# A change to a kernel

A Trainium2 kernel in Tile. Each change is traced through the code before it is run; then its result is given, and at the end why.

## The inputs

From the reference program:

~~~python
D_MODEL = 2048
BATCH = 1
SEQ = 512
DEPTH = 1
DEC_BATCH = 8
DEC_SEQ = 1
PAST_LEN = 4096
PAGE_SIZE = 128
MIX_WIDTH = D_MODEL
DN_WIDTH = MIX_WIDTH // 2
DN_HEADS = 8
DN_HEAD_DIM = DN_WIDTH // DN_HEADS
CONV_W = 4
CHUNK = 64
POOL_WIDTH = MIX_WIDTH - DN_WIDTH
POOL_WINDOWS = (2, 4, 8, 16)
N_POOL_GROUPS = len(POOL_WINDOWS)
POOL_GROUP = POOL_WIDTH // N_POOL_GROUPS
POOL_BUF = max(POOL_WINDOWS) - 1
D_FF = -(-8 * D_MODEL // (3 * 256)) * 256
IN_COLS = 4 * DN_WIDTH + 2 * DN_HEADS + POOL_WIDTH
EPS = 1e-6
kernel_name = "hymba_gdn_pool_decoder_step"
_drawn_inputs = setup_inputs
def setup_inputs(seed: int = 0) -> dict:
    key = jax.random.key(seed)
    ks = jax.random.split(key, 20)
    f32 = jnp.float32
    def nrm(k, shape, scale):
        return jax.random.normal(k, shape, f32) * scale
    x_prompt = nrm(ks[0], (BATCH, SEQ, D_MODEL), 1.0)
    x_sample = nrm(ks[1], (DEC_BATCH, DEC_SEQ, D_MODEL), 1.0)
    state_delta = nrm(ks[2], (DEPTH, DEC_BATCH, DN_HEADS, DN_HEAD_DIM, DN_HEAD_DIM), DN_HEAD_DIM ** -0.5)
    state_conv = nrm(ks[3], (DEPTH, DEC_BATCH, CONV_W - 1, 3 * DN_WIDTH), 1.0)
    state_pool = nrm(ks[4], (DEPTH, DEC_BATCH, POOL_BUF, POOL_WIDTH), 1.0)
    norm_mix = 1.0 + nrm(ks[5], (DEPTH, D_MODEL), 0.02)
    w_in = nrm(ks[6], (DEPTH, D_MODEL, IN_COLS), D_MODEL ** -0.5)
    conv_w = nrm(ks[7], (DEPTH, CONV_W, 3 * DN_WIDTH), CONV_W ** -0.5)
    a_log = jnp.log(jax.random.uniform(ks[8], (DEPTH, DN_HEADS), f32, 1.0, 16.0))
    dt = jnp.exp(jax.random.uniform(ks[9], (DEPTH, DN_HEADS), f32, math.log(1e-3), math.log(1e-1)))
    dt_bias = dt + jnp.log(-jnp.expm1(-dt))
    dn_norm = 1.0 + nrm(ks[10], (DEPTH, DN_HEAD_DIM), 0.02)
    w_pool = nrm(ks[11], (DEPTH, N_POOL_GROUPS, POOL_GROUP, POOL_GROUP), POOL_GROUP ** -0.5)
    pool_scale = 1.0 + nrm(ks[12], (DEPTH, POOL_WIDTH), 0.1)
    w_out = nrm(ks[13], (DEPTH, MIX_WIDTH, D_MODEL), (2 * DEPTH * MIX_WIDTH) ** -0.5)
    norm_ffn = 1.0 + nrm(ks[14], (DEPTH, D_MODEL), 0.02)
    w_gate_up = nrm(ks[15], (DEPTH, D_MODEL, 2 * D_FF), D_MODEL ** -0.5)
    w_down = nrm(ks[16], (DEPTH, D_FF, D_MODEL), (2 * DEPTH * D_FF) ** -0.5)
    norm_final = 1.0 + nrm(ks[17], (D_MODEL,), 0.02)
    return {"x_prompt": x_prompt, "x_sample": x_sample,
            "state_delta": state_delta, "state_conv": state_conv, "state_pool": state_pool,
            "norm_mix": norm_mix, "w_in": w_in, "conv_w": conv_w, "a_log": a_log,
            "dt_bias": dt_bias, "dn_norm": dn_norm, "w_pool": w_pool, "pool_scale": pool_scale,
            "w_out": w_out, "norm_ffn": norm_ffn, "w_gate_up": w_gate_up, "w_down": w_down,
            "norm_final": norm_final}
def setup_inputs(seed=0):
    import zlib
    import numpy as np
    out = dict(_drawn_inputs(seed))
    spreads = {}
    factors = {'dn_norm': 8.0, 'norm_ffn': 5.457, 'norm_final': 2.816}
    for name, (base, spread) in spreads.items():
        noise = np.random.default_rng([zlib.crc32(name.encode()), seed]).standard_normal(out[name].shape)
        drawn = base * np.exp(spread * noise) if base else spread * noise
        out[name] = __import__('jax').numpy.asarray(drawn.astype(out[name].dtype))
    for name, factor in factors.items():
        out[name] = (out[name] * factor).astype(out[name].dtype)
    return out
~~~

## The kernel

This version passes the check below. Parts that the changes do not touch are left out, as marked.

~~~python
from contextlib import ExitStack
import concourse.bass as bass
import concourse.tile as tile
from concourse import mybir
from concourse._compat import with_exitstack
from concourse.masks import make_identity
F32 = mybir.dt.float32
F32R = mybir.dt.float32r
I32 = mybir.dt.int32
AF = mybir.ActivationFunctionType
ALU = mybir.AluOpType
AX = mybir.AxisListType
PSUM = bass.MemoryType.PSUM
DRAM = bass.MemoryType.DRAM
P = 128
# ... lines 16 to 18 left out
SEQ = 512
NTOK = NB + SEQ
H = 8
NCH = 4
# ... lines 23 to 27 left out
HALF = NTOK // 2
FP = FT // 2
SIZES = (7, 7, 8)
HG = 8
BUFS = {
    "ext": 2, "y": 1, "ys": 1, "g3": 3, "junk": 1, "ss": 2, "rr": 2, "nb": 1, "u": 1, "tm": 2, "xt_": 1, "uu": 2,
    "qts": 1, "fq": 2, "aq": 1, "vs": 2, "bt": 2, "tq": 1, "R": 2, "W": 2, "S": 2, "so": 2, "ro": 2, "s0": 2, "s2": 1, "kd": 4, "st": 2,
}
SKEW = 3
# ... lines 37 to 43 stand in the diff
        self.now += 1
        for i, tasks in enumerate(self.tracks):
            self.wait[i] -= 1
            while tasks and self.wait[i] <= 0 and self.now >= tasks[0][1]:
                n = next(tasks[0][0], None)
                if n is None:
                    tasks.pop(0)
                else:
                    self.wait[i] = n
    def finish(self, track):
        while self.tracks[track]:
            self.step()
@with_exitstack
def decoder_kernel(ctx, tc, x_prompt, x_sample, state_delta, state_conv, state_pool, norm_mix, w_in,
# ... lines 58 to 61 left out
    te, act, dve, pool, sp = nc.tensor, nc.scalar, nc.vector, nc.gpsimd, nc.sync
    const = ctx.enter_context(tc.tile_pool(name="const", bufs=1))
    dram = ctx.enter_context(tc.tile_pool(name="dram", bufs=1, space=DRAM))
    ps_mm = ctx.enter_context(tc.tile_pool(name="ps_mm", bufs=3, space=PSUM))
    ps_dn = ctx.enter_context(tc.tile_pool(name="ps_dn", bufs=5, space=PSUM))
    wpl = ctx.enter_context(tc.tile_pool(name="wpl", bufs=3))
    xs_ = ExitStack()
    xpl = xs_.enter_context(tc.tile_pool(name="xpl", bufs=1))
    mpl = ctx.enter_context(tc.tile_pool(name="mpl", bufs=1, side="right"))
    c1s = ExitStack()
    c1 = c1s.enter_context(tc.tile_pool(name="c1", bufs=1, side="right"))
# ... lines 73 to 93 left out
    mixb = mpl.tile([P, 8, NTOK], F32, name="mixb")
    mix = [mixa[:, k, :] for k in range(8)] + [mixb[:, k, :] for k in range(8)]
# ... lines 96 to 100 left out
    weave = Weave()
    def granule(view, k0, n, mcols, parts=None):
# ... lines 103 to 106 left out
        def load(ks=slice(0, n)):
            sp.dma_start(raw[:, :f].rearrange("p (k c) -> p k c", k=n)[:, ks, :], view[:, k0 + ks.start:k0 + ks.stop, :])
        def cut(eng, r=slice(0, f)):
# ... lines 110 to 118 left out
        else:
            parts.append((load, cut))
        return (hi[:, :f].rearrange("p (k c) -> p k c", k=n),
                lo[:, :f].rearrange("p (k c) -> p k c", k=n))
    def weights(view, K, parts=None):
# ... lines 124 to 127 left out
        for n in sizes:
            hi, lo = granule(view, k0, n, P, parts)
            for j in range(n):
                out.append((hi[:, j, :], lo[:, j, :]))
# ... lines 132 to 141 left out
    def product(w, hi, lo, evict, skew=SKEW):
# ... lines 143 to 147 left out
        for i in range(K + skew):
# ... lines 149 to 152 left out
            if i >= skew:
                step(acc, w, hi, lo, 1, i - skew)
                if i < K + skew - 1:
                    weave.step()
        finish(1)
        weave.step()
    def split(hi, lo, src):
        act.copy(hi, src)
        dve.tensor_tensor(lo, src, hi.bitcast(F32), op=ALU.subtract)
    def part(hk, half, k0=0, k1=8):
        return (mixa, mixb)[hk][:, k0:k1, HALF * half:HALF * half + HALF]
    def subtract(dst, a, b):
        n = dst.shape[1]
        for r in (slice(0, n // 2), slice(n // 2, n)):
            dve.tensor_tensor(dst[:, r, :], a[:, r, :], b[:, r, :], op=ALU.subtract)
# ... lines 168 to 172 left out
    def pow_mhalf(out, src):
        n = src.shape[0]
        pool.tensor_tensor(out, src, mhalf[:n, :src.shape[1]], op=ALU.pow)
# ... lines 176 to 192 left out
        return prm[:, 112 + k:113 + k]
    def nfin(k):
        return prm[:, 128 + k:129 + k]
    def pscale(k):
        return prm[:, 144 + k:145 + k]
    dnw = prm[:, 152:153]
    pres = ExitStack()
    pre = pres.enter_context(tc.tile_pool(name="pre", bufs=1))
    ccs = pre.tile([P, NB, 24], F32, name="ccs")
# ... lines 202 to 211 stand in the diff
            normed_out(ccs[:, :, t], acc, 0, NB, 0)
        else:
            normed_out(ext[:, 3 + 256:3 + 512], acc, 264, NTOK, 264)
    with tc.tile_pool(name="ph0", bufs=2) as ph0, tc.high_priority(offset=10 * AHEAD), tc.manual_schedule():
        pr0 = ph0.tile([KT, P], F32, name="pr0", bufs=1)
        pr1 = ph0.tile([112, P], F32, name="pr1", bufs=1)
        pr2 = ph0.tile([32, P], F32, name="pr2", bufs=1)
        wba_raw = ph0.tile([P, KT, 16], F32, name="wba_raw", bufs=1)
        ss0 = ph0.tile([P, 10], F32, name="ss0", bufs=1)
        rs0 = ph0.tile([P, 8], F32, name="rs0", bufs=1)
        sel = ph0.tile([P, NB], F32, name="sel", bufs=1)
        xts = [ph0.tile([P, D if ti else P], F32, name=f"xt{ti}", bufs=1) for ti in range(5)]
        def span(ti):
            return slice(NB + P * (ti - 1), NB + P * ti) if ti else slice(0, NB)
        def square_sums(ti, eng, cols=slice(0, D), j=0):
            src, out = xts[ti][:, cols], ss0[:, 2 * ti + j:2 * ti + j + 1]
            sq = ph0.tile([P, D // 2], mybir.dt.bfloat16, name=f"sq{j}", bufs=1)[:, :src.shape[1]]
            if eng is act:
                act.activation(sq, src, AF.Square, accum_out=out)
            else:
                dve.scalar_tensor_tensor(sq, src, 1.0, src, op0=ALU.mult, op1=ALU.mult, accum_out=out)
# ... lines 233 to 247 left out
        class Block:
            def __init__(self, ci, j):
                self.ci, self.k = ci, 2 * j
                self.cols = slice(NB + 256 * ci, NB + 256 * ci + 256)
                self.raw = (mixa, mixb)[j // 4][:, self.k % 8:self.k % 8 + 2, self.cols]
                self.hi = xh[:, self.k:self.k + 2, self.cols]
                self.lo = xl[:, self.k:self.k + 2, self.cols]
            def turn(self, ts=(0, 1)):
                if 0 in ts:
                    self.pt = pst()
                for kk in range(2):
                    for t in ts:
                        c = 256 * kk + P * t
                        te.transpose(self.pt[:, c:c + P],
                                     xts[1 + 2 * self.ci + t][:, (self.k + kk) * P:(self.k + kk + 1) * P], ident)
# ... lines 263 to 275 left out
        def load_x(ti):
            sp.dma_start(xts[ti], x_prompt[0][P * (ti - 1):P * ti, :])
# ... lines 278 to 281 left out
        hi3, lo3 = (ph0.tile([P, HG * P], F32R, name=f"{x}3", bufs=1) for x in ("hi", "lo"))
# ... lines 283 to 286 left out
        parts[0][0](slice(0, 2))
        load_x(2)
        parts[0][0](slice(2, HG))
# ... lines 290 to 293 left out
        sp.dma_start(raw3.rearrange("p (k c) -> p k c", k=HG), win_view(1024 + P)[:, HG:2 * HG, :])
        sp.dma_start(wba_raw, w_in[0].rearrange("(k p) c -> p k c", p=P)[:, :, 4096:4112])
        sp.dma_start(pr1[96:112, :], norm_ffn[0].rearrange("(t p) -> t p", p=P))
        sp.dma_start(pr1[0:96, :], conv_w[0].rearrange("i (t p) -> (i t) p", p=P))
        sp.dma_start(pr2[0:16, :], norm_final.rearrange("(t p) -> t p", p=P))
        sp.dma_start(pr2[16:24, :], pool_scale[0].rearrange("(t p) -> t p", p=P))
        sp.dma_start(pr2[24:25, :], dn_norm[0:1, :])
        sp.dma_start(adt[:, 0:H], a_log[0:1, :].broadcast_to([P, H]))
        sp.dma_start(adt[:, H:2 * H], dt_bias[0:1, :].broadcast_to([P, H]))
# ... lines 303 to 309 left out
        half = slice(0, D // 2), slice(D // 2, D)
# ... lines 311 to 318 left out
        def spill(kg):
            m, r = (mixa, mixb)[kg // 2], slice(4 * (kg % 2), 4 * (kg % 2) + 4)
# ... lines 321 to 327 left out
        for i in range(4):
            B[i].turn((0,))
        for h in range(2):
            act.copy((mixa, mixb)[h][:, :, 0:NB],
                     ptp[:, P:2 * P].rearrange("p (b k) -> p k b", k=KT)[:, 8 * h:8 * h + 8, :])
        square_sums(0, act, slice(0, P))
        xms = ph0.tile([P, KT, NB], F32, name="xms", bufs=1)
        for h in range(2):
            r = slice(8 * h, 8 * h + 8)
            dve.tensor_tensor(xms[:, r, :], (mixa, mixb)[h][:, :, 0:NB],
                              prm[:, 96 + 8 * h:104 + 8 * h].rearrange("p (k o) -> p k o", o=1)
                              .broadcast_to([P, 8, NB]), op=ALU.mult)
        act.copy(xh[:, :, 0:NB], xms)
        sb = ph0.tile([P, P], F32, name="sb", bufs=1)
# ... lines 342 to 344 left out
        parts[0][1](act, slice(0, 2 * P))
        parts[0][1](dve, slice(0, 2 * P))
        dgs, pbs = {1: diagonal(1)}, {}
        for i in range(4):
            B[i].turn((1,))
# ... lines 350 to 352 left out
        parts[0][1](act, slice(2 * P, HG * P))
        B[0].low()
        for i in range(17):
# ... lines 356 to 367 left out
            if i == 0:
                parts[0][1](dve, slice(2 * P, HG * P))
# ... lines 370 to 380 left out
            if i in (1, 3):
                parts[1][1](dve, slice(2 * P * (i - 1), 2 * P * (i + 1)))
# ... lines 383 to 397 left out
            if i + 4 < 16:
                B[i + 4].turn()
# ... lines 400 to 431 left out
    with ExitStack() as p1:
        p1.enter_context(tc.manual_schedule(engines={mybir.EngineType.PE}))
        gt = p1.enter_context(tc.tile_pool(name="gt", bufs=1))
        d1 = p1.enter_context(tc.tile_pool(name="d1", bufs=1))
        def d1tile(tag, shape, name, dtype=F32):
            return (pre if tag == "ext" else d1).tile(shape, dtype, tag=tag, name=name, bufs=BUFS[tag])
        def scratch(*tags):
            width = {"nb": 1024, "u": 1024}
            tiles = [[d1tile(t, [P, width.get(t, SEQ)], "sc_" + t), 0] for t in tags]
            def take(n):
                for x in tiles:
                    if x[1] + n <= x[0].shape[1]:
# ... lines 444 to 452 left out
        gcr_d = dram.tile([H, SEQ], F32, name="gcr_d")
        def gates():
            take = scratch("aq", "g3")
            bas = d1tile("s0", [32, NTOK], "bas")
            for c0, c1 in CHUNKS:
                pa = pst()[:32, :c1 - c0]
                for k in range(KT):
                    te.matmul(pa, wba[:, k, :], xh[:, k, c0:c1], start=(k == 0), stop=False)
                    te.matmul(pa, wba[:, k, :], xl[:, k, c0:c1], start=False, stop=(k == KT - 1))
                    if k % 8 == 7:
                        yield 1
                normed_out(bas[:, c0:c1], pa, c0, c1, c0)
            yield 2
# ... lines 466 to 470 left out
            with tc.high_priority(offset=AHEAD):
# ... lines 472 to 475 left out
                bt = take(80).rearrange("p (c j) -> p c j", c=5)
                dve.tensor_tensor(bt, bt2[:, :, 0:16], bt2[:, :, 16:32], op=ALU.add)
                al, db = adt[:, 0:H], adt[:, H:2 * H]
                eb = take(5 * H).rearrange("p (c h) -> p c h", c=5)
                dve.tensor_scalar(eb, bt[:, :, 0:8], -80.0, None, op0=ALU.max)
# ... lines 481 to 489 left out
                dve.tensor_tensor(ax, bt[:, :, 8:16], db.rearrange("p (o h) -> p o h", o=1).broadcast_to([P, 5, H]),
# ... lines 491 to 504 left out
                dve.scalar_tensor_tensor(gtok, ax, -1.0, al.rearrange("p (o h) -> p o h", o=1).broadcast_to([P, 5, H]),
                                         op0=ALU.mult, op1=ALU.mult)
            yield 20
# ... lines 508 to 511 left out
            te.matmul(pg[:, 64:96], ones, g4, start=True, stop=True)
            v3 = lambda a: a.rearrange("p (c h) -> p c h", c=NCH)
            dve.tensor_copy(gcs, v3(pg[:, 0:32]))
            act.activation(negc, v3(pg[:, 0:32]), AF.Exp)
            dve.tensor_scalar(negc, negc, -1.0, None, op0=ALU.mult)
            act.activation(edec, v3(pg[:, 32:64]), AF.Exp)
            act.activation(egl, v3(pg[:, 64:96]), AF.Exp)
            pr = pst()
            for c in range(NCH):
# ... lines 521 to 527 stand in the diff
            ds_ = take(2 * H * NB)[:NB].rearrange("p (a b) -> p a b", b=NB)
            dve.tensor_tensor(ds_, es.rearrange("p a (h o) -> p (a h) o", o=1).broadcast_to([NB, 2 * H, NB]),
                              ident[:NB, :NB].rearrange("p (o b) -> p o b", o=1).broadcast_to([NB, 2 * H, NB]),
                              op=ALU.mult)
            yield 4
            pe_ = pst()
            te.matmul(pe_[:, 0:128], ones[:NB, :], ds_.rearrange("p a b -> p (a b)"), start=True, stop=True)
            dve.tensor_copy(sgb.rearrange("p a h b -> p (a h b)"), pe_[:, 0:128])
        scv = gt.tile([P, 24, NB], F32, name="scv")
# ... lines 537 to 543 left out
        def load_rows(rows, tags):
            out = []
            r0 = 0
            for tag in tags:
                n = min(rows.shape[0] - r0, SEQ)
                if n < P:
                    nt = d1tile(tag, [P, P], "nt")
                    pool.dma_start(nt[:n, :], rows[r0:r0 + n, :])
                    out.append((r0, [nt[:n, :]]))
                else:
                    n = n // P * P
                    nt = d1tile(tag, [P, NCH, P], "nt")
                    pool.dma_start(nt[:, :n // P, :], rows[r0:r0 + n, :].rearrange("(j p) c -> p j c", p=P))
                    out.append((r0, [nt[:, j, :] for j in range(n // P)]))
                r0 += n
            return out
        def turned(dst, pieces):
            for r0, tiles in pieces:
                pt = pst()
                n = 0
                for t in tiles:
                    m = t.shape[0]
                    te.transpose(pt[:, n:n + m], t, ident[:m, :m])
                    n += m
                dve.tensor_copy(dst[:, r0:r0 + n], pt[:, :n])
                yield 1
        def states():
            take = scratch("u", "nb")
# ... lines 572 to 574 left out
            yield 10
            yield from turned(sct.rearrange("p b i t -> p (b i t)"), conv_rows)
            tm = take(192).rearrange("p (t b) -> p t b", t=24)
            for i in range(3):
                wv = prm[:, i * 24:(i + 1) * 24].rearrange("p (t o) -> p t o", o=1).broadcast_to([P, 24, NB])
# ... lines 580 to 587 left out
            yield from turned(spf, pool_rows)
# ... lines 589 to 601 left out
            sp.dma_start(nc_sample[0, :, 0:2, :], state_conv[0, :, 1:3, :])
            sp.dma_start(np_sample[0, :, 0:14, :], state_pool[0, :, 1:15, :])
        utfs = []
        for i in range(2):
            ut = gt.tile([P, 2, NCH, P], F32, name=f"utf{i}")
            pool.memset(ut, 0.0)
            utfs.append(ut)
        sck = gt.tile([P, H, 3, NCH], F32, name="sck")
        nd_d = dram.tile([H, 4, NCH, 32, 32], F32, name="nd_d")
        ud_d = dram.tile([H, 4, 2, NCH, 32, 32], F32, name="ud_d")
        def v3(a):
            return a.rearrange("p (c j) -> p c j", c=NCH)
        def bc3(a):
            return a.rearrange("p (c o) -> p c o", o=1).broadcast_to([P, NCH, P])
        def ck(c):
            return slice(P * c, P * (c + 1))
        def qkv_tile(sec, h, out, ext=None):
            t = sec * 8 + h
            if ext is None:
                ext = columns()
                product(weights(win_view(sec * 1024 + h * P), KT), xhk, xlk,
                        lambda ci, c0, c1, acc: to_columns(ext, t, ci, acc))
            y = d1tile("y", [P, SEQ], "y")
            dve.tensor_scalar(y, ext[:, 0:SEQ], cw(0, t), None, op0=ALU.mult)
            for i in range(1, 4):
                dve.scalar_tensor_tensor(y, ext[:, i:i + SEQ], cw(i, t), y, op0=ALU.mult, op1=ALU.add)
            act.activation(out, y, AF.Silu)
            pool.tensor_copy(ccp[:, :, t], ext[:, SEQ:SEQ + 3])
        tok_d = dram.tile([4, H, P, SEQ], F32, name="tok_d")
        def by_chunk(a):
            return a.rearrange("p (i c q) -> p c i q", i=4, c=NCH)
        def by_column(a):
            return a.rearrange("p (i q) -> p i q", i=4)
        def scaled(a, s):
# ... lines 636 to 658 stand in the diff
                                         op0=ALU.subtract, op1=ALU.min)
            act.activation(dm, dm, AF.Exp)
            return gcb, dm
        def squares(src, ss):
            junk = d1tile("junk", [P, P], "junk")
            for c in range(NCH):
                act.activation(junk, src[:, ck(c)], AF.Square, accum_out=ss[:, c:c + 1])
        def keys(h):
            kT, nn = mixb[:, h % 4, 0:SEQ], mixb[:, 4 + h % 4, 0:SEQ]
            _, dm = decay(h)
# ... lines 669 to 671 left out
            ss = d1tile("ss", [P, NCH], "ss")
            junk = d1tile("junk", [P, P], "junk")
            for c in range(NCH):
                dve.scalar_tensor_tensor(junk, gp_[:, ck(c)], 1.0, ident, op0=ALU.mult, op1=ALU.mult,
                                         accum_out=ss[:, c:c + 1])
            dve.tensor_scalar(ss, ss, EPS, None, op0=ALU.add)
            rr = d1tile("rr", [P, NCH], "rr")
            pow_mhalf(rr, ss)
            fk, ik, ad = sck[:, h, 0, :], sck[:, h, 1, :], sck[:, h, 2, :]
            dve.tensor_tensor(fk, rr, rr, op=ALU.mult)
            dve.tensor_tensor(fk, fk, btok[:, 0:4, h], op=ALU.mult)
            dve.tensor_tensor(ik, ss, rr, op=ALU.mult)
            dve.tensor_tensor(ad, fk, edec[:, :, h], op=ALU.mult)
            for c in range(NCH):
                dve.scalar_tensor_tensor(nn[:, ck(c)], gp_[:, ck(c)], fk[:, c:c + 1], dm[:, ck(c)],
                                         op0=ALU.mult, op1=ALU.mult)
            yield 6 if h < 3 else 2
# ... lines 689 to 705 stand in the diff
                w = 32 - t
                tm = d1tile("tm", [64, 256], "tm")
                tv = tm[:, 0:t * w].rearrange("p (s j) -> p s j", j=w)
# ... lines 709 to 728 stand in the diff
            xt_ = d1tile("xt_", [P, NCH, 96], "xt_")
            act.copy(xt_, v3(xp)[:, :, 0:96])
            cur = d1tile("uu", [P, SEQ], "uu")
            pool.tensor_copy(v3(cur), udf)
            yield 2
            for it in range(3):
                yp = v3(pst())
                j = slice(32 * it + 32, P)
                for c in range(NCH):
                    te.matmul(yp[0:96, c, j], xt_[:, c, :], udf[:, c, j] if it == 0 else v3(cur)[:, c, j],
                              start=True, stop=True)
                dve.scalar_tensor_tensor(v3(cur)[0:96, :, j], yp[0:96, :, j], -1.0, udf[0:96, :, j],
                                         op0=ALU.mult, op1=ALU.add)
                if it == 0:
                    dve.tensor_tensor(v3(kd), v3(kd), bc3(sck[:, h, 2, :]), op=ALU.mult)
                if it == 2:
                    gq_ = pst()
                    for c in range(NCH):
                        te.matmul(gq_[:, ck(c)], kT[:, ck(c)], qT[:, ck(c)], start=True, stop=True)
                    aq = d1tile("aq", [P, SEQ], "aq")
# ... lines 749 to 754 stand in the diff
            op_ = pst()
            S = None
            for c in range(NCH):
                if S is None:
                    R = by_chunk(vs)[:, c]
                else:
                    kp = pst()
                    te.matmul(kp[:, 0:P], kT[:, ck(c)], S, start=True, stop=True)
                    Rt = d1tile("R", [P, P], "R")
                    dve.scalar_tensor_tensor(by_column(Rt), by_column(kp[:, 0:P]), negc[:, c, h:h + 1],
                                             by_chunk(vs)[:, c], op0=ALU.mult, op1=ALU.add)
                    R = Rt
                    yield 2
# ... lines 768 to 771 left out
                yield 2
                dp = pst()
                te.matmul(dp[:, 0:P], kd[:, ck(c)], W, start=True, stop=True)
                S2 = d1tile("S", [P, P], "S")
                if S is None:
                    dve.tensor_copy(S2, dp[:, 0:P])
                else:
                    dve.scalar_tensor_tensor(S2, S, egl[:, c, h:h + 1], dp[:, 0:P], op0=ALU.mult, op1=ALU.add)
                    te.matmul(op_[:, ck(c)], qts[:, ck(c)], S, start=True, stop=False)
# ... lines 781 to 791 stand in the diff
                    dve.tensor_scalar(fq, fq, float(P) ** -0.5, None, op0=ALU.mult)
            sp.dma_start(nd_prompt[0, 0, h], S)
            so = d1tile("so", [P, NCH], "so")
            squares(op_, so)
            ro = d1tile("ro", [P, NCH], "ro")
            dve.tensor_tensor(ro, fq, fq, op=ALU.mult)
            dve.tensor_tensor(so, so, ro, op=ALU.mult)
            dve.tensor_scalar(so, so, 1.0 / P, EPS, op0=ALU.mult, op1=ALU.add)
            pow_mhalf(ro, so)
# ... lines 801 to 808 stand in the diff
        smp = {}
        def sample_norms():
            take = scratch("nb", "u")
            smp["take"] = take
            ys = take(192).rearrange("p (t b) -> p t b", t=24)
            dve.tensor_tensor(ys, ccs.rearrange("p b t -> p t b"),
                              prm[:, 72:96].rearrange("p (t o) -> p t o", o=1).broadcast_to([P, 24, NB]), op=ALU.mult)
            dve.tensor_tensor(ys, ys, scv, op=ALU.add)
            act.activation(kqs[:, :, :, 1], ys[:, 0:8, :], AF.Silu)
            act.activation(kqs[:, :, :, 0], ys[:, 8:16, :], AF.Silu)
            act.activation(vsm, ys[:, 16:24, :], AF.Silu)
# ... lines 820 to 824 left out
            yield 8
# ... lines 826 to 836 left out
        def sample_product(h):
            pk = pst()
            for hf in range(2):
                s0 = d1tile("uu", [P, 4, P], "s0")
                sp.dma_start(s0, state_delta[0, 4 * hf:4 * hf + 4, h].rearrange("b k v -> k b v"))
                for j in range(4):
                    b = 4 * hf + j
                    te.matmul(pk[:, 2 * b:2 * b + 2], s0[:, j, :], kqs[:, h, b, :], start=True, stop=True)
                    yield 1
            dve.tensor_copy(smp["kq"][:, 16 * h:16 * h + 16], pk[:, 0:16])
        def sample_out():
# ... lines 848 to 864 left out
            yield 4
# ... lines 866 to 877 left out
            sp.dma_start(u_d, ur)
            yield 1
        def conv_out():
            for half in range(2):
# ... lines 882 to 888 left out
                yield 1
# ... lines 890 to 893 left out
            sp.dma_start(nc_prompt[0, 0].rearrange("j (t p) -> (j t) p", p=P), st[:72, :])
# ... lines 895 to 932 left out
        def pool_mix(gi, dh, dl):
            hi, lo = granule(wpv[:, gi], 0, 2, 256)
            yield 1
            for mo in range(2):
                w = [(hi[:, k, mo * P:(mo + 1) * P], lo[:, k, mo * P:(mo + 1) * P]) for k in range(2)]
                m = 8 + 2 * gi + mo
                for ci, (c0, c1) in enumerate(CHUNKS):
                    acc = {ci: pst()[:, :c1 - c0]}
                    for k in range(2):
                        step(acc, w, dh, dl, ci, k)
                    with tc.high_priority(offset=AHEAD):
                        act.activation(mix[m][:, c0:c1], acc[ci], AF.Copy, scale=pscale(m - 8))
                    yield 1
        def pool_out():
# ... lines 947 to 951 left out
                act.dma_start(np_sample[0, b, 14, :].rearrange("(t p) -> t p", p=P), st[8 * b:8 * b + 8, :])
            yield 1
            pt = pst()
            te.transpose(pt[:120, 0:P], pcp.rearrange("p j t -> p (j t)"), ident)
            st = d1tile("st", [P, P], "st")
            dve.tensor_copy(st[:120, :], pt[:120, 0:P])
            sp.dma_start(np_prompt[0, 0].rearrange("j (t p) -> (j t) p", p=P), st[:120, :])
        def qv_tiles(h):
# ... lines 960 to 975 stand in the diff
                         {0: ext_first, 1: ext_second}.get(h))
# ... lines 977 to 984 stand in the diff
                z_tile(h)
            for h in range(4 * b, 4 * b + 4):
                qv_tiles(h)
        weave.add(conv_out())
        weave.add(sample_norms())
        for h in range(H):
            weave.add(sample_product(h))
        weave.add(sample_out())
        splits = {}
        def operands(t):
            gi = t // 2
            if gi not in splits:
                tags = ("ext", "ext") if gi == 3 else (("aq", "vs"), ("qts", "xt_"))[gi % 2]
                dh = [d1tile(x, [P, NTOK], "dh", F32R) for x in tags]
                dl = [d1tile("kd", [P, NTOK], "dl", F32R) for _ in range(2)]
                splits[gi] = dh, dl
            return splits[gi][0][t % 2], splits[gi][1][t % 2]
# ... lines 1002 to 1008 stand in the diff
        for k in order[:14]:
            split(xhk[k], xlk[k], mix[k])
        w = weights(w_out[0].rearrange("(k p) c -> p k c", p=P)[:, :, 8 * P:9 * P], KT)
        acc_out = [ps_mm.tile([P, HALF], F32, tag="mm", name="mm") for _ in range(3)]
        def step_out(i, half):
            k = order[i]
            (wh, wl), c = w[k], slice(HALF * half, HALF * half + HALF)
            acc = acc_out[2 if half else k // 8]
# ... lines 1017 to 1020 left out
        for i in range(KT + SKEW):
            if i == 14:
                weave.finish(1)
# ... lines 1024 to 1029 left out
            weave.step()
# ... lines 1031 to 1033 left out
    def stacked(name, bufs=1, side="left"):
        stack = ExitStack()
        return stack, stack.enter_context(tc.tile_pool(name=name, bufs=bufs, side=side, reuse_waits="tile"))
# ... lines 1037 to 1057 left out
    fb = mixb.rearrange("p k c -> p (k c)")
    quarters = mixa[:, 0:4, :].rearrange("p k c -> p (k c)").rearrange("p (q c) -> p q c", q=8)
    rows = [mix[m] for m in (4, 5, 10, 11, 12, 13, 14, 15)]
    def load_raw(src, t=None):
        if t is None:
            t = wpl.tile([P, HG * P], F32, tag="raw", name="raw")
        t = t[:, :src.shape[1] * P]
        sp.dma_start(t.rearrange("p (k c) -> p k c", c=P), src)
        return t
    def cut_raw(raw, pool_=wpl):
        n = raw.shape[1]
# ... lines 1069 to 1073 left out
    def passes(acc, w, form, start=True, stop=True, ks=None):
        (wh, wl), (xf, xg) = w, forms[form]
        for k in ks or range(wh.shape[1]):
            te.matmul(acc, wh[:, k, :], xf[:, k, :], start=start and k == 0, stop=False)
            te.matmul(acc, wh[:, k, :], xg[:, k, :], start=False, stop=False)
            te.matmul(acc, wl[:, k, :], xf[:, k, :], start=False, stop=stop and k == wh.shape[1] - 1)
    class Pair:
# ... lines 1081 to 1086 left out
        def add(self, name):
            r = self.raw
            a, b, dst, op = {"S3": ("A11", "A21", "A21", ALU.subtract), "S2": ("A22", "S3", "A22", ALU.subtract),
                             "S1": ("S2", "A11", "A11", ALU.add), "S4": ("A12", "S2", "A12", ALU.subtract)}[name]
            r[name] = r[dst]
            dve.tensor_tensor(r[name], r[a], r[b], op=op)
        def multiply(self, n):
# ... lines 1094 to 1101 left out
            passes(self.bank[n], self.w[w], form, ks=range(k0, self.w[w][0].shape[1]))
# ... lines 1103 to 1120 left out
        def plain(self, hook):
            w = self.w
            a, (b0, *c) = [pst()[:, :HALF] for _ in range(2)], [pst()[:, :HALF] for _ in range(3)]
# ... lines 1124 to 1144 left out
    class LastPair(Pair):
# ... lines 1146 to 1150 left out
        def add(self, name):
            r = self.raw
            a, b, dst, op = {"S3": ("A11", "A21", "A21", ALU.subtract), "S2": ("A22", "S3", "S3", ALU.subtract),
                             "S1": ("S2", "A11", "A11", ALU.add), "S4": ("A12", "S2", "S2", ALU.subtract)}[name]
            r[name] = r[dst]
            dve.tensor_tensor(r[name], r[a], r[b], op=op)
# ... lines 1157 to 1159 left out
            def add(x, a, b=None):
                dve.tensor_tensor(x, a, x if b is None else b, op=ALU.add)
# ... lines 1162 to 1211 left out
    def gate_out(i, half, a, b):
        c = slice(HALF * half, HALF * half + HALF)
# ... lines 1214 to 1230 left out
    def sample_state(i):
        h, hf = divmod(i, 2)
        bs = slice(4 * hf, 4 * hf + 4)
# ... lines 1234 to 1237 left out
        pool.dma_start(ub.rearrange("p b v -> p (b v)"),
                       u_d[r0:r0 + 4, :].rearrange("(o b) v -> o (b v)", o=1).broadcast_to([P, 4 * P]))
        yield
        kv = kns[:, h, bs].rearrange("p (b o) -> p b o", o=1).broadcast_to([P, 4, P])
        eg = sgb[:, 0, h, bs].rearrange("p (b o) -> p b o", o=1).broadcast_to([P, 4, P])
# ... lines 1243 to 1246 left out
        yield
# ... lines 1248 to 1259 left out
    def diagonals(rv):
        dg = p2a.tile([P, HALF], F32, tag="dg", name="dg", bufs=1)
# ... lines 1262 to 1272 left out
    def normed(hk, half, k0, k1, eng=dve):
        x, rb = part(hk, half, k0, k1), rb2[:, HALF * half:HALF * half + HALF]
        eng.tensor_tensor(x, x, rb.rearrange("p (o c) -> p o c", o=1).broadcast_to([P, k1 - k0, HALF]), op=ALU.mult)
# ... lines 1276 to 1278 left out
    def cut_form(name, src, k0=0, k1=8):
        hi, lo = forms[name]
        cuts = [slice(k, k + 2) for k in range(k0, k1, 2)]
        for r in cuts:
            act.copy(hi[:, r, :], src[:, r, :])
        for r in cuts:
            dve.tensor_tensor(lo[:, r, :], src[:, r, :], hi[:, r, :].bitcast(F32), op=ALU.subtract)
    clock, ready, weigh = [0], [], []
    def out_pair(m0):
        def out(i, half, a, b):
# ... lines 1289 to 1291 left out
            if half:
                ready.append((m0 + i, clock[0]))
        return Pair(lambda i, j: wov[:, 8 * j:8 * j + 8, (m0 + i) * P:(m0 + i + 1) * P], out)
    def squares_out(now=False):
        while ready and (now or ready[0][1] + 1 < clock[0]):
            m, _ = ready.pop(0)
            sq = p2.tile([P, NTOK], F32, tag="sq", name="sq")
            act.activation(sq, mix[m], AF.Square)
            pool.dma_start(h_d[m], mix[m])
            (dve if now else pool).tensor_tensor(sqa, sqa, sq, op=ALU.add)
            weigh.append((m, clock[0] + 3))
        while weigh and (now or weigh[0][1] <= clock[0]):
            m, _ = weigh.pop(0)
# ... lines 1305 to 1310 left out
    sp.dma_start(xr, xs_d[8])
# ... lines 1312 to 1323 left out
    acc9 = [pst()[:, :HALF] for _ in range(3)]
# ... lines 1325 to 1335 left out
    halves = slice(0, HALF), slice(HALF, NTOK)
# ... lines 1337 to 1340 left out
    act.activation(sqa, mix[8], AF.Square)
    pool.dma_start(h_d[8], mix[8])
    weigh.append((8, 0))
# ... lines 1344 to 1352 left out
    ready.append((9, 2))
# ... lines 1354 to 1370 left out
    acc_a, acc_b, acc_c = ([pst()[:, :HALF] for _ in range(2)] for _ in range(3))
# ... lines 1372 to 1378 left out
    def high(name, src, k):
        act.copy(forms[name][0][:, k:k + 2, :], src[:, k:k + 2, :])
    def low(name, src, k):
        hi, lo = forms[name]
        dve.tensor_tensor(lo[:, k:k + 2, :], src[:, k:k + 2, :], hi[:, k:k + 2, :].bitcast(F32), op=ALU.subtract)
    def stream(name, src, make, lag=1):
        for i in range(4 + lag):
            if i < 4:
                make(2 * i)
                high(name, src, 2 * i)
            if i >= lag:
                low(name, src, 2 * (i - lag))
    def minus(dst, a, b):
        def make(k):
            r = slice(k, k + 2)
            dve.tensor_tensor(dst[:, r, :], a[:, r, :], b[:, r, :], op=ALU.subtract)
# ... lines 1395 to 1398 left out
    def finish(i, half, acc):
        c = slice(HALF * half, HALF * half + HALF)
        add_to(i, half, acc)
        sq = p2.tile([P, NTOK], F32, tag="sq", name="sq")[:, c]
        act.activation(sq, mix[KT - 2 + i][:, c], AF.Square)
# ... lines 1404 to 1450 left out
    def two():
        return [pst()[:, :HALF] for _ in range(2)]
    c0 = [ps_mm.tile([P, HALF], F32, tag="mm", name="mm") for _ in range(2)]
    a0 = two()
    halves = slice(0, HALF), slice(HALF, NTOK)
# ... lines 1456 to 1534 left out
    def fetch(name, part_):
        n = SIZES[part_]
        staged[name] = []
        for r in range(0, n, 2):
            k = min(2, n - r)
            if part_ == 0:
                st = rows[len(spare) % len(rows)]
                spare.append(name)
            else:
                st = stage[-1][1].tile([P, NTOK], F32, tag="st", name="st", bufs=7)
# ... lines 1545 to 1547 left out
            staged[name].append((r, st))
    def fill(name, part_):
# ... lines 1550 to 1552 left out
        for r, st in staged.pop(name):
            k = st.shape[1]
# ... lines 1555 to 1557 left out
    def squares(now=False):
        if ready and (now or ready[0][3] < clock[0]):
            m, c0, c1, _ = ready.pop(0)
# ... lines 1561 to 1563 left out
            act.activation(sq[:, c0:c1], x, AF.Square)
            act.activation(x, x, AF.Copy, scale=nfin(m))
            if not first:
                adding.append((sq[:, c0:c1], sq2[:, c0:c1]))
    late = {}
    def add_up(eng=dve, n=9):
        while adding and n:
            n -= 1
            sq, total = adding.pop(0)
            eng.tensor_tensor(total, total, sq, op=ALU.add)
    def down_pair(part_, mp):
# ... lines 1575 to 1579 left out
        def out(i, half, a, b):
# ... lines 1581 to 1583 left out
            if half and part_ == len(SIZES) - 1:
                ready.append((2 * mp + i, 0, NTOK, clock[0]))
        def done(i, half):
# ... lines 1587 to 1589 left out
            m, c = 2 * mp + i, slice(HALF * half, HALF * half + HALF)
            last = half in late
            sq = sql[:, c] if last else wdp.tile([P, HALF], F32, tag="sqh", name="sqh")
            act.activation(sq, mix[m][:, c], AF.Square)
# ... lines 1594 to 1609 left out
    def turn(events, p, r21, part_=0):
        for x in events:
            if x[0] == "+":
                p.load(x[1:], r21 if x == "+A21" else None)
            elif x[0] in "A-":
                p.cut(x.strip("-"))
            elif x[0] == "S":
                p.add(x)
            elif x[0] == "<":
                fetch(x[1:], part_)
            else:
                fill(x, part_)
    def run(pairs, r21, hook=None, order=FIRST, last=None):
        if stage:
            stage.pop()[0].close()
        def during(q, j):
            if hook:
                hook(q, j)
            if last and q == len(pairs) - 1:
                turn(TAIL.get(j, ()), last, r21)
# ... lines 1630 to 1632 left out
        stage.append(stacked("st"))
    def cross(part_, last, done=None, then=None):
# ... lines 1635 to 1637 left out
        last.plain(lambda step: turn(LAST[step], dps[part_][0], r21, part_))
        if done:
            done()
        dps[part_][0].plain(lambda step: turn(HEAD[step], dps[part_][1], r21_, part_))
# ... lines 1642 to 1650 left out
    def tile_(t):
        return slice(NB + P * t, NB + P * t + P)
# ... lines 1653 to 1659 left out
    def roots_of(pn, tiles):
        n = len(tiles)
        sv = wdp.tile([P, 2], F32, tag="sv", name="sv", bufs=3)
        rs = wdp.tile([P, 2], F32, tag="rv", name="rv", bufs=3)
# ... lines 1664 to 1670 left out
    def sample_squares():
        s8 = wdp.tile([P, NB], F32, name="s8")
        pool.tensor_tensor(s8, sq2[:, 0:NB], sql[:, 0:NB], op=ALU.add)
        ss = wdp.tile([P, P], F32, name="sqs")
        pool.tensor_copy(ss.rearrange("p (b k) -> p b k", b=NB),
                         s8.rearrange("p (b o) -> p b o", o=1).broadcast_to([P, NB, KT]))
        return ss
# ... lines 1678 to 1684 left out
    def out_groups(t, kgs):
        for kg in kgs:
# ... lines 1687 to 1698 left out
            if not todo:
                sp.dma_start(y_prompt[0][P * t:P * t + P, 1024 * (kg // 2):1024 * (kg // 2) + 1024], ot)
    def wide_bank():
        return ps_mm.tile([P, 512], F32, tag="mm", name="mm")
    def sample_rows():
        xs = fins[0][1].tile([P, P], F32, name="xs", bufs=1)
        for m in range(2):
            pool.tensor_copy(xs.rearrange("p (b k) -> p k b", b=NB)[:, 8 * m:8 * m + 8, :], (mixa, mixb)[m][:, :, 0:NB])
        return xs
    def sample_out_rows(pt):
        o = fins[0][1].tile([P, P], F32, name="os", bufs=1)
# ... lines 1710 to 1716 left out
    sss, ssp = stacked("ss", 2, "right")
# ... lines 1718 to 1729 left out
    stage.pop()[0].close()
# ... lines 1731 to 1737 left out
    stage.pop()[0].close()
    for x in ("T4", "T3", "T2"):
        fls[x].close()
    fins.append(stacked("fin", 6))
    turn_tokens(3, (2, 3, 1))
    pn = token_sums((0, 1))
    ss = sample_squares()
# ... lines 1745 to 1755 left out
    te.matmul(pt[:, P:P + 2], ss, ones[:, 0:2], start=True, stop=True)
# ... lines 1757 to 1776 left out
def kernel(**inputs):
# ... lines 1778 to 1780 left out
    from concourse import mybir as _mybir
    from concourse.bass_utils import run_bass_kernel_spmd as _run
    nc = _bacc.Bacc("TRN2", target_bir_lowering=False, num_devices=1, dynamic_dma_scratch_size=8192)
    arrays, args = {}, []
    for name in _INS:
        a = _np.ascontiguousarray(inputs[name])
        arrays[f"in_{name}_dram"] = a
        args.append(nc.dram_tensor(f"in_{name}_dram", a.shape, _mybir.dt.from_np(a.dtype), kind="ExternalInput").ap())
    for i, (shape, dtype) in enumerate(_OUTS):
        dt = _mybir.dt.from_np(_np.dtype(dtype))
        args.append(nc.dram_tensor(f"out_{i}_dram", shape, dt, kind="ExternalOutput").ap())
# ... lines 1792 to 1795 left out
~~~

## The check

Each version is built for the chip and then run in the instruction-level simulator with its race detector on. The run must end, and the outputs must be finite and agree with the reference within bounds. A version can fail by a data race, a semaphore race, a deadlock, NaN or inf, wrong values, a read of memory that it has not written, or a refusal by the build. The simulator fills memory that was never written with NaN and refuses most reads of bytes that still belong to an earlier tile. Tile gives a tile its slot at its first write; tiles of one tag take their slots in the order in which the code first writes them, while other ready work may be reordered; a deadlock over slots is found when the kernel is built. The race detector takes semaphore waits and drains, with what follows from them, as order. Queue order serves between TensorE's matmuls and transposes, except in the row-tile case below; on another engine it does not order a compute instruction's write after an earlier compute instruction's read, whatever the distance. It also counts as data races, when nothing orders them, two engines on one PSUM bank and 32-partition quadrant, reads included; two matmuls from different row tiles of one tiling mode into one bank and quadrant; and two Pool instructions in which different Q7 cores both read or both write the same 16 partitions, the cores being counted from each operand's start partition. A wait on an engine's compute instruction covers its earlier compute instructions. Most reads of SBUF or PSUM bytes last written under another tensor's name are refused, padding included.

## Change 1, to the kernel above

~~~diff
--- before.py
+++ after.py
@@ -37,7 +37,7 @@
 AHEAD = 2000
 class Weave:
     def __init__(self):
-        self.tracks, self.wait, self.now = ([], []), [0, 0], 0
+        self.tracks, self.wait, self.now = ([], [], [], []), [0] * 4, 0
     def add(self, task, track=0, delay=0):
         self.tracks[track].append((task, self.now + delay))
     def step(self):
@@ -202,10 +202,12 @@
     rb = pre.tile([P, NTOK], F32, name="rb")
     def normed_out(out, acc, c0, c1, base):
         dve.tensor_tensor(out, acc[:, c0 - base:c1 - base], rb[:out.shape[0], c0:c1], op=ALU.mult)
+    exts = [pre.tile([P, 3 + SEQ], F32, tag="ext", name="ext", bufs=2) for _ in range(2)]
+    for ext in exts:
+        pool.memset(ext[:, 0:3], 0.0)
     def columns():
-        ext = pre.tile([P, 3 + SEQ], F32, tag="ext", name="ext", bufs=2)
-        pool.memset(ext[:, 0:3], 0.0)
-        return ext
+        exts.append(exts.pop(0))
+        return exts[1]
     def to_columns(ext, t, ci, acc):
         if ci == 0:
             normed_out(ext[:, 3:3 + 256], acc, NB, 264, 0)
@@ -521,7 +523,7 @@
                 te.matmul(pr[:H, P * c:P * (c + 1)], gtok[:, c, :], triu, start=True, stop=True)
             gr = d1tile("vs", [H, SEQ], "gr")
             dve.tensor_copy(gr, pr[:H, :])
-            pool.dma_start(gcr_d, gr)
+            sp.dma_start(gcr_d, gr)
             es = take(2 * H)[:NB].rearrange("p (a h) -> p a h", a=2)
             act.activation(es[:, 0, :], gtok[:NB, 4, :], AF.Exp)
             dve.tensor_copy(es[:, 1, :], btok[:NB, 4, :])
@@ -636,23 +638,39 @@
             a = a.rearrange("p (i c q) -> p i c q", i=4, c=NCH)
             dve.tensor_tensor(a, a, s.rearrange("p (o c u) -> p o c u", o=1, u=1).broadcast_to([P, 4, NCH, 32]),
                               op=ALU.mult)
-        def turn_blocks(kind, h, src, dst):
+        def turn(kind, h, src, dst):
             bt, d = d1tile("bt", [P, SEQ], "bt"), tok_d[kind, h]
             if kind % 2:
                 dve.transpose(bt, src)
                 d = d.rearrange("p f -> (p f)").rearrange("(c p f) -> c p f", c=NCH, p=P)
-                sp.dma_start(d.rearrange("c p f -> p c f"), v3(bt))
+                pool.dma_start(d.rearrange("c p f -> p c f"), v3(bt))
                 rows = d.rearrange("c (i p) (j q) -> j p (c i) q", p=32, q=32)
             else:
                 dve.transpose(bt.rearrange("p (j c q) -> p c j q", j=4, c=NCH),
                               src.rearrange("p (c j q) -> p c j q", j=4, c=NCH))
-                sp.dma_start(d, bt)
+                pool.dma_start(d, bt)
                 rows = d.rearrange("(i p) (j f) -> j p i f", p=32, j=4)
+            yield 6
+            if kind == 0:
+                dst = qks[h] = d1tile("tq", [P, SEQ], "qk")
             for j in range(4):
-                sp.dma_start(dst[32 * j:32 * j + 32, :].rearrange("p (n q) -> p n q", n=rows.shape[2]), rows[j])
+                pool.dma_start(dst[32 * j:32 * j + 32, :].rearrange("p (n q) -> p n q", n=rows.shape[2]), rows[j])
+            if kind == 3:
+                weave.add(gate(h, dst), 3, 8)
+        def query_rows(h, qT):
+            yield from turn(0, h, qT, None)
+        def key_rows(h):
+            kds[h] = d1tile("kd", [P, SEQ], "kd")
+            yield from turn(1, h, mixb[:, h % 4, 0:SEQ], kds[h])
+        def cleared(h):
+            nn3 = v3(mixb[:, 4 + h % 4, 0:SEQ])
+            for q in range(4):
+                r = slice(32 * q, 32 * q + 32)
+                pool.memset(nn3[r, :, r], 0.0)
+            yield 1
         def decay(h):
             gcb = d1tile("g3", [P, SEQ], "gcb")
-            pool.dma_start(gcb, gcr_d[h:h + 1, :].broadcast_to([P, SEQ]))
+            sp.dma_start(gcb, gcr_d[h:h + 1, :].broadcast_to([P, SEQ]))
             dm = d1tile("g3", [P, SEQ], "dm")
             for c in range(NCH):
                 dve.scalar_tensor_tensor(dm[:, ck(c)], gcb[:, ck(c)], gcs[:, c, h:h + 1], mneg,
@@ -689,17 +707,15 @@
             nn3 = v3(nn)
             for q in range(4):
                 r = slice(32 * q, 32 * q + 32)
-                pool.dma_start(nd_d[h, q].rearrange("c s j -> s c j"), nn3[r, :, r])
-            for q in range(4):
-                r = slice(32 * q, 32 * q + 32)
-                pool.memset(nn3[r, :, r], 0.0)
+                sp.dma_start(nd_d[h, q].rearrange("c s j -> s c j"), nn3[r, :, r])
+            weave.add(cleared(h), 2, 5)
         def eliminate(b):
             hs = slice(4 * b, 4 * b + 4)
             nb = d1tile("nb", [64, 32, 32], "nb")
-            pool.dma_start(nb.rearrange("p s j -> p (s j)"), nd_d[hs].rearrange("h q c s j -> (h q c) (s j)"))
+            sp.dma_start(nb.rearrange("p s j -> p (s j)"), nd_d[hs].rearrange("h q c s j -> (h q c) (s j)"))
             u = d1tile("u", [64, 32, 32], "u")
             uf = u.rearrange("p s j -> p (s j)")
-            yield 10
+            yield 14
             pool.memset(uf, 0.0)
             pool.memset(uf[:, 0:1024:33], 1.0)
             for t in range(31, 0, -1):
@@ -709,20 +725,18 @@
                 dve.tensor_tensor(tv, nb[:, 0:t, t:t + 1].broadcast_to([64, t, w]),
                                   u[:, t:t + 1, t:32].broadcast_to([64, t, w]), op=ALU.mult)
                 dve.tensor_tensor(u[:, 0:t, t:32], u[:, 0:t, t:32], tv, op=ALU.subtract)
-            pool.dma_start(ud_d[hs, :, 0].rearrange("h q c s j -> (h q) c (s j)"), uf)
+            sp.dma_start(ud_d[hs, :, 0].rearrange("h q c s j -> (h q) c (s j)"), uf)
             ut = d1tile("nb", [64, 32, 32], "ut")
             dve.tensor_copy(ut, u.rearrange("p s j -> p j s"))
-            pool.dma_start(ud_d[hs, :, 1].rearrange("h q c s j -> (h q) c (s j)"), ut.rearrange("p s j -> p (s j)"))
+            sp.dma_start(ud_d[hs, :, 1].rearrange("h q c s j -> (h q) c (s j)"), ut.rearrange("p s j -> p (s j)"))
             yield 1
-        def delta(h, qT, qk, vs):
+        def delta(h, qT, vs):
             kT, nn, kd = mixb[:, h % 4, 0:SEQ], mixb[:, 4 + h % 4, 0:SEQ], kds[h]
             fk, ik = sck[:, h, 0, :], sck[:, h, 1, :]
             utf = utfs[h % 2]
             udf, tdf = utf[:, 0], utf[:, 1]
             gcb, dm = decay(h)
             act.activation(gcb, gcb, AF.Exp)
-            qts = d1tile("qts", [P, SEQ], "qts")
-            dve.tensor_tensor(qts, qT, gcb, op=ALU.mult)
             xp = pst()
             for c in range(NCH):
                 te.matmul(xp[:, P * c:P * c + 96], nn[:, ck(c)], tdf[:, c, 0:96], start=True, stop=True)
@@ -749,6 +763,8 @@
                     for c in range(NCH):
                         dve.scalar_tensor_tensor(aq[:, ck(c)], gq_[:, ck(c)], fk[:, c:c + 1], dm[:, ck(c)],
                                                  op0=ALU.mult, op1=ALU.mult)
+                    qts = d1tile("qts", [P, SEQ], "qts")
+                    dve.tensor_tensor(qts, qT, gcb, op=ALU.mult)
                 if it == 1:
                     scaled(vs, ik)
                 yield 2
@@ -781,11 +797,11 @@
                 te.matmul(op_[:, ck(c)], aq[:, ck(c)], W, start=(S is None), stop=True)
                 S = S2
                 yield 1
-                if c == 1:
+                if c == 2:
                     ss = d1tile("ss", [P, NCH], "ss")
                     junk = d1tile("junk", [P, P], "junk")
                     for j in range(NCH):
-                        act.activation(by_column(junk), by_chunk(qk)[:, j], AF.Square, accum_out=ss[:, j:j + 1])
+                        act.activation(by_column(junk), by_chunk(qks[h])[:, j], AF.Square, accum_out=ss[:, j:j + 1])
                     dve.tensor_scalar(ss, ss, EPS, None, op0=ALU.add)
                     fq = d1tile("fq", [P, NCH], "fq")
                     pow_mhalf(fq, ss)
@@ -801,8 +817,7 @@
             dve.tensor_tensor(ro, ro, fq, op=ALU.mult)
             on = nn
             dve.tensor_tensor(v3(on), v3(op_), bc3(ro), op=ALU.mult)
-            turn_blocks(3, h, on, on)
-            weave.add(gate(h, on), 1, 12)
+            weave.add(turn(3, h, on, on), 2, 3)
         def gate(h, on):
             dve.scalar_tensor_tensor(mix[h][:, NB:NTOK], on, dnw, mix[h][:, NB:NTOK], op0=ALU.mult, op1=ALU.mult)
             yield 1
@@ -960,16 +975,15 @@
             utf = utfs[h % 2].rearrange("p a c j -> p (a c) j")
             for q in range(4):
                 r = slice(32 * q, 32 * q + 32)
-                pool.dma_start(utf[r, :, r], ud_d[h, q].rearrange("a c s j -> s (a c) j"))
+                sp.dma_start(utf[r, :, r], ud_d[h, q].rearrange("a c s j -> s (a c) j"))
             vs = d1tile("vs", [P, SEQ], "vs")
             qkv_tile(2, h, vs)
-            turn_blocks(2, h, vs, vs)
+            weave.add(turn(2, h, vs, vs), 2, 5)
             qT = d1tile("s0", [P, SEQ], "qT")
             qkv_tile(0, h, qT)
-            qk = d1tile("tq", [P, SEQ], "qk")
-            turn_blocks(0, h, qT, qk)
-            weave.add(delta(h, qT, qk, vs), 0, 1)
-        kds = {}
+            weave.add(query_rows(h, qT), 2, 9 if h % 4 else 17)
+            weave.add(delta(h, qT, vs), 0, 1 if h % 4 else 12)
+        kds, qks = {}, {}
         for b in range(2):
             for h in range(4 * b, 4 * b + 4):
                 qkv_tile(1, h, mixb[:, h % 4, 0:SEQ],
@@ -977,8 +991,7 @@
                 if h == 0:
                     weave.add(states())
                     weave.add(gates(), 1)
-                kds[h] = d1tile("kd", [P, SEQ], "kd")
-                turn_blocks(1, h, mixb[:, h % 4, 0:SEQ], kds[h])
+                weave.add(key_rows(h), 2, 5)
                 weave.add(keys(h), 1, 16)
             weave.add(eliminate(b), 1)
             for h in range(4 * b, 4 * b + 4):
@@ -1002,7 +1015,7 @@
         for t in (6, 7, 4, 5, 2, 3, 0, 1):
             pool_tile(t, operands)
             if t % 2:
-                weave.add(pool_mix(t // 2, *splits[t // 2]), 1, 12 if t > 1 else 7)
+                weave.add(pool_mix(t // 2, *splits[t // 2]), 1, 20 if t == 7 else 12 if t > 1 else 7)
         weave.add(pool_out(), 0, 6)
         order = [*range(8), 14, 15, 12, 13, 10, 11, 8, 9]
         subtract(part(0, 1), part(0, 1), part(0, 0))
~~~

### Trace

1. Hunks in order.
 - `Weave`: four tracks instead of two.
 - `exts`: two "ext" tiles made once in `pre`, columns 0:3 zeroed once on Pool; `columns()` rotates them.
 - `gcr_d` store: Pool queue to SP queue.
 - `turn`, `query_rows`, `key_rows`, `cleared`: the block transposes become generators on track 2, with DMAs on the Pool queue; the "tq" tile is made inside; the gate moves to track 3. `decay` loads over SP.
 - `keys`: `nd_d` stores on SP; the diagonal memsets move into `cleared`.
 - `eliminate`: DMAs on SP, yield 14.
 - `delta`: "qts" is made at `it == 2`; the squares of qk move to `c == 2` and read `qks[h]`; the result turn goes to track 2.
 - `qv_tiles`, K loop: new delays. `pool_mix` for t == 7 gets delay 20.

2. Rotation of `exts`. Start [A, B]. First call: `exts.append(exts.pop(0))` gives [B, A] and returns A. Second: [A, B], returns B. Third: A. Strict alternation over two slots, as bufs=2 gave before. `to_columns` writes 3:259 and 259:515; `y` reads 0:515. Does anything touch 0:3 between? The printed writers start at 3, so the zeros last, under the same tile name. A reuse after two tiles overwrites bytes whose readers (`y`, the `ccp` copy) precede it in code, and Tile emits the WAR waits.

3. Could another "ext" tile enter while A or B is still needed? `operands(6)` takes ("ext", "ext") after the last `qv_tiles(7)`, and the printed code calls `columns()` only from `qkv_tile` (and the unprinted first two K tiles). The tags of `load_rows` and the body of `pool_tile` are left out. The printed order closes.

4. Clock. `product` runs `weave.step()` 15 times plus one: 16 steps. A `yield n` resumes n steps later. Let T be the start of `qv_tiles(h)`. V is done at T+16, Q at T+32, and the next head starts at T+32.
 For h % 4 != 0: `turn(2)` runs T+21 to T+27; `query_rows` T+41 to T+47; `delta` starts T+33. Its yields: 2, three of 2, then c=0: 2+1, later c: 2+2+1. Total 8+3+15 = 26, end T+59.

5. Does `delta` read `vs` before its rows return? `scaled(vs, ik)` runs at `it == 1`, T+37; the rows were written at T+27. `by_chunk(vs)` comes later still. Closed.

6. Does `qks[h]` exist when read? The read follows the yield 1 of c=2: offset 8+3+5+5 = 21, so T+54. The tile is made and written at T+47. Head 0 or 4: `delta` starts T+44, reads at T+65; `query_rows` runs T+49 to T+55. Head 1: `delta(0)` holds track 0 until T0+70, so `delta(1)` reads at T0+91. Track 2 there: `turn(2,1)` T0+55 to 61, `query_rows(1)` T0+73 to 79, `turn(3,0)` to 85. Head 2: T0+97 start, `turn(2,2)` done at T0+91. In the steady state `turn(3,h)` runs T+62 to T+68, before `query_rows(h+1)` at T+73. No lookup precedes its assignment.

7. Slots with longer lives. "tq" has one: qk(h) is last read at T+54, qk(h+1) is written at T+79; for head 0, T0+65 against T0+79. "s0" has two: qT(h) is read until `it == 2` (about T+39), its slot is rewritten at T+96. "vs" has two: last read near T+59, rewritten at T+80; for head 1, about T0+96 against `vs(3)` at T0+112. "kd" has four: `kd(4)` takes the place of `kd(0)` long after `delta(0)`. "g3" has three: gcb and dm now both live to `it == 2`; the next `decay` comes after that, at T+65, and `keys(4)` at T3+64 is after T3+39. No slot cycle follows.

8. Is `nn` cleared in time and not early? In `keys` the four SP stores of `nn3[r, :, r]` come first in code, and `cleared` is added after them, so Tile orders each memset behind the store's read. `delta` needs zeros in its `xp` product. The first two K tiles may come with their columns ready, so take them as free: K ends at 32, the four z tiles near 96 (z body left out), qv(0) starts at 96, `delta(0)` at 140. Track 1: gates about 30, keys to about 51 to 60, so `cleared(3)` near 65. Closed. The memsets are on partitions 32q, legal starts, the same four operands as before.

9. Is `ud_d` ready when `qv_tiles` loads `utf`? `eliminate(0)` starts near 51 to 60; with 14 instead of 10 it issues the stores by about 75, before 96. Second block: `keys(7)` is ready at T3+112, `eliminate(1)` ends near T3+130, `qv_tiles(4)` starts at T3+160. `utf` reuse: `delta(0)` reads until T0+50, reload at T0+64; `delta(1)` until T0+76, reload at T0+96. Both hold.

10. `on = nn` is rewritten in place by `turn(3)`. All reads of `on` by `dve.transpose` precede the four row DMAs, and `gate` is added only after them. Can `keys(h+4)` overwrite first? Gate of head 3: T3+76; `keys(7)` at T3+112. Gate of head 0 near T0+93, `keys(4)` at T0+160. Holds.

11. The last head is the tight place: the gate left track 1, which used to order it against `pool_mix(3)`, and that one writes mix[15] = mixb[:, 7], which is nn(7). `delta(7)` ends T7+59, `turn(3,7)` runs T7+62 to T7+68, the gate is ready T7+76. Pool tiles 6 and 7, at 16 steps each, end at T7+64, delay 20 gives T7+84. Eight steps of margin. The splits of mix[7] come after six more pool tiles, so tracks 2 and 3 are drained without `finish`. Pool operands: "kd" for t=6 takes the slot of `kd(4)`; "aq" for t=4 is written near T7+80, after `delta(7)`. Step bodies of `pool_tile` are left out.

12. DRAM staging. `tok_d`, `nd_d`, `ud_d`, `gcr_d` are Tile tiles, so write and readback are joined by a semaphore wait on whichever queue. The Trainium skill's DMA page says the same queue does not order a dependent DMA; the completion wait does. The operands are plain fp32 copies, legal on Pool; the heaviest has 512 runs, like those `load_rows` already sends there. No cast, no PSUM.

13. Names. A later `def turn(events, ...)` rebinds `turn` in the same function. Every call of the generator happens in this phase, and its tasks are drained before that def runs. `qks`, `kds` and `gate` are bound before first use.

14. SP queue: the moved DMAs wait for work earlier in code, so program order remains a valid schedule with no wait on a later item. Growth in SBUF is nil.

15. Weighing. No certain fault was found. The riskiest new access is the gate's read of nn(7) against `pool_mix(3)`, closed by `12 if t > 1 else 7` becoming `20 if t == 7`, next the read of `qks[h]`, closed by the move to `c == 2`. What remains is risk in unprinted users of "ext" and in `pool_tile`. The forecast is a pass.

Verdict before the run: it passes the check (chance of passing: 84 in 100).

### Result

The version passed the check. It also gave the right result on a Trainium2 chip.

## Why change 1 passed

A near version read memory that it had not written, or went out of bounds:

~~~text
RuntimeError: Attempt to read data for sbuf tensor qk_2867 (id: 296) accessed memory that's potentially conflicting with
  - qk_2438 (line 439, id: 244)
~~~

From that version to this one:

~~~diff
--- before.py
+++ after.py
@@ -38,5 +38,5 @@
 class Weave:
     def __init__(self):
-        self.tracks, self.wait, self.now = ([], [], []), [0, 0, 0], 0
+        self.tracks, self.wait, self.now = ([], [], [], []), [0] * 4, 0
     def add(self, task, track=0, delay=0):
         self.tracks[track].append((task, self.now + delay))
@@ -652,9 +652,12 @@
                 rows = d.rearrange("(i p) (j f) -> j p i f", p=32, j=4)
             yield 6
+            if kind == 0:
+                dst = qks[h] = d1tile("tq", [P, SEQ], "qk")
             for j in range(4):
                 pool.dma_start(dst[32 * j:32 * j + 32, :].rearrange("p (n q) -> p n q", n=rows.shape[2]), rows[j])
             if kind == 3:
-                yield 7
-                gate(h, dst)
+                weave.add(gate(h, dst), 3, 8)
+        def query_rows(h, qT):
+            yield from turn(0, h, qT, None)
         def key_rows(h):
             kds[h] = d1tile("kd", [P, SEQ], "kd")
@@ -728,5 +731,5 @@
             sp.dma_start(ud_d[hs, :, 1].rearrange("h q c s j -> (h q) c (s j)"), ut.rearrange("p s j -> p (s j)"))
             yield 1
-        def delta(h, qT, qk, vs):
+        def delta(h, qT, vs):
             kT, nn, kd = mixb[:, h % 4, 0:SEQ], mixb[:, 4 + h % 4, 0:SEQ], kds[h]
             fk, ik = sck[:, h, 0, :], sck[:, h, 1, :]
@@ -799,5 +802,5 @@
                     junk = d1tile("junk", [P, P], "junk")
                     for j in range(NCH):
-                        act.activation(by_column(junk), by_chunk(qk)[:, j], AF.Square, accum_out=ss[:, j:j + 1])
+                        act.activation(by_column(junk), by_chunk(qks[h])[:, j], AF.Square, accum_out=ss[:, j:j + 1])
                     dve.tensor_scalar(ss, ss, EPS, None, op0=ALU.add)
                     fq = d1tile("fq", [P, NCH], "fq")
@@ -818,4 +821,5 @@
         def gate(h, on):
             dve.scalar_tensor_tensor(mix[h][:, NB:NTOK], on, dnw, mix[h][:, NB:NTOK], op0=ALU.mult, op1=ALU.mult)
+            yield 1
         smp = {}
         def sample_norms():
@@ -978,8 +982,7 @@
             qT = d1tile("s0", [P, SEQ], "qT")
             qkv_tile(0, h, qT)
-            qk = d1tile("tq", [P, SEQ], "qk")
-            weave.add(turn(0, h, qT, qk), 2, 9 if h % 4 else 17)
-            weave.add(delta(h, qT, qk, vs), 0, 1 if h % 4 else 12)
-        kds = {}
+            weave.add(query_rows(h, qT), 2, 9 if h % 4 else 17)
+            weave.add(delta(h, qT, vs), 0, 1 if h % 4 else 12)
+        kds, qks = {}, {}
         for b in range(2):
             for h in range(4 * b, 4 * b + 4):
~~~

The easiest place to break is `delta(h)` reading qk before the rows are written in code order. Let T0 be the start of `qv_tiles(0)`, a head taking 32 steps. Track 0 is assumed free of a sample backlog.

`delta(1)` ends at T0+96 and adds `turn(3, 1, ...)`, due T0+99, just before head 2's query turn is added. `delta(2)` starts at T0+97 and reads qk 21 steps later, at T0+118.

In the near version `yield 7` held track 2 for each gate. Head 1's result turn ran T0+99 to 112, so the query turn ran 112 to 118. `Weave.step` visits track 0 first, so the read was emitted before the write in that same step. With one "tq" slot, those bytes were last the previous qk's, as the message says of `qk_2867` and `qk_2438`. That the pair is heads 2 and 1 is likely; the message names no head.

Here `weave.add(gate(h, dst), 3, 8)` frees track 2. The result turn ends at 105, the query rows are written at 111, seven steps before the read. `qks[h] = d1tile("tq", ...)` also moves the tile beside its write, so a late write would be a failed lookup. The rule, emission order within `step`, comes from the code; the refusal comes from the message.

The trace in hindsight. The forecast was right. Step 6 decided it: it asked whether `qks[h]` exists when read. It worked out heads 0 and 1, but for head 2 stopped at `turn(2,2) done at T0+91` and closed with "the steady state". That left uncomputed the head whose query turn has no slack on track 2, where the result turn ends and the query turn starts at T0+105, the write is at 111 and the read at 118. Step 15 did rank this read, second.

Two statements are false. Step 15 has the read of `qks[h]` closed by the move to `c == 2`; the near version already had that move and still failed, and what closes the read is that the gate's wait left track 2. Step 7 has qT(h) read only until about T+39; the query turn transposes it at T+41, still well before its slot is rewritten at T+96, so this slip does no harm. Steps 3, 8 and 11 rested on left-out lines: "ext" users, the z tiles and `pool_tile`. The pass settles for the simulator that those places hold. The trace named no second fault.

To carry over. When work is moved into queued generator tasks, work out the emission step of each write and its read for every head, the one where a late task ends as the next is added included. A delay inside one task holds all tasks behind it, and a tie goes to the lower track.
